# A change to a kernel

A Trainium2 kernel in Tile. Each change is traced through the code before it is run; then its result is given, and at the end why.

## The inputs

From the reference program:

~~~python
D_MODEL = 1024
BATCH = 1
SEQ = 256
DEPTH = 2
N_A = DEPTH // 2
N_B = DEPTH - N_A
CONV_WIDTH = 31
N_HEADS = 8
HEAD_DIM = 64
V_DIM = 2 * HEAD_DIM
QK_WIDTH = 2 * N_HEADS * HEAD_DIM
V_WIDTH = N_HEADS * V_DIM
N_BUCKETS = 32
MAX_DISTANCE = 128
Q_BLOCK = 128
N_EXPERTS = 16
N_GROUPS = 4
EXPERTS_PER_GROUP = N_EXPERTS // N_GROUPS
TOP_K = 2
D_EXPERT = 512
ALPHA = (2.0 * DEPTH) ** 0.25
BETA = (8.0 * DEPTH) ** -0.25
LN_EPS = 1e-5
DEPTH_2 = 1
ATTN_HEADS = 8
ATTN_KV_GROUPS = 2
IDX_HEADS = 4
IDX_DIM = 64
TOPK_MAX = 256
NUM_BUCKETS = 32
HGRN_HEADS = 4
HGRN_DIM = 128
HGRN_CHUNK = 64
CONV_W = 512
CONV_K = 3
D_FF = 4 * D_MODEL
ATTN_W = ATTN_HEADS * HEAD_DIM
KV_W = ATTN_KV_GROUPS * HEAD_DIM
HGRN_W = HGRN_HEADS * HGRN_DIM
N_BRANCH = 3
EPS = 1e-6
SPLITS = (ATTN_W, KV_W, KV_W,
          IDX_HEADS * IDX_DIM, IDX_DIM, IDX_HEADS,
          HGRN_W, HGRN_W, HGRN_W, HGRN_W,
          CONV_W, CONV_W, CONV_W,
          N_BRANCH * D_MODEL)
def setup_inputs(seed=0):
    out = dict(first_inputs(seed))
    for name, value in second_inputs(seed + 1).items():
        if name != "x":
            out[name + "_2"] = value
    return out
def setup_inputs(seed=0):
    import zlib
    import numpy as np
    out = dict(_drawn_inputs(seed))
    spreads = {}
    factors = {'b_subln_g': 2.743,
     'q_norm_g_2': 8.0,
     'k_norm_g_2': 8.0,
     'hgrn_norm_g_2': 8.0,
     'ln_mlp_g_2': 3.355}
    for name, (base, spread) in spreads.items():
        noise = np.random.default_rng([zlib.crc32(name.encode()), seed]).standard_normal(out[name].shape)
        drawn = base * np.exp(spread * noise) if base else spread * noise
        out[name] = __import__('jax').numpy.asarray(drawn.astype(out[name].dtype))
    for name, factor in factors.items():
        out[name] = (out[name] * factor).astype(out[name].dtype)
    return out
~~~

## The kernel

This version passes the check below. Parts that the changes do not touch are left out, as marked.

~~~python
import math
from contextlib import ExitStack, contextmanager
import numpy as np
import concourse.bass as bass
import concourse.tile as tile
from concourse import mybir
from concourse._compat import with_exitstack
from concourse.bass import ds
from concourse.masks import make_identity
F32 = mybir.dt.float32
F32R = mybir.dt.float32r
BF16 = mybir.dt.bfloat16
I32 = mybir.dt.int32
AF = mybir.ActivationFunctionType
OP = mybir.AluOpType
AX = mybir.AxisListType
PSUM = bass.MemoryType.PSUM
P = 128
T = 256
D = 1024
# ... lines 21 to 39 left out
PLAN = ("f1 q0 q1 f0 K0 Q0 s0 s1 t0 c0 r0 c2 t1 g0 g1 i0 t2 t3 t4 r1 g2 r2 g3 t5 r3 c1 r4 r5 c3 t6 t7 r6 i1 r7 g4 h0 "
        "c5 c4 i2 h1 h2 g10 r8 g11 g5 r9 g6 i3 r10 r11 r12 g8 g9 h3 g7 h4")
TQ, TB = 4, 8
class Weights:
    def __init__(self, kernel, srcs, depth):
        self.kernel, self.srcs, self.depth = kernel, srcs, depth
        self.loaded, self.parts, self.splits = [], [], 0
# ... lines 47 to 53 left out
        self.loaded.append(u)
    def split(self):
        nc = self.kernel.nc
        i, half = divmod(self.splits, 2)
        u = self.loaded[i]
        k, m = u.shape[1] // 2, u.shape[2]
        src = u[:, half * k:half * k + k]
# ... lines 61 to 67 stand in the diff
        self.splits += 1
    def split_to(self, n):
        while self.splits < min(2 * len(self.srcs), n):
            while len(self.loaded) < min(len(self.srcs), self.splits // 2 + self.depth):
                self.load()
            self.split()
class Kernel:
# ... lines 75 to 81 left out
    def fresh(self):
        self.x = [[self.consts.tile([P, 512], F32, name="x", tag="x", bufs=4) for _ in range(2)] for _ in range(2)]
# ... lines 84 to 110 left out
    def rows(self, src, kind=""):
        k, n = src.shape[0] // P, src.shape[1]
        assert k * n <= UNIT
        t = self.unit([k, n], kind=kind)
        self.nc.sync.dma_start(t, src.rearrange("(k p) n -> p k n", p=P))
# ... lines 116 to 121 left out
        first = c.tile([P, P + NPC], F32, name="first")
# ... lines 123 to 133 left out
        self.before, o = second[:, o:o + 16], o + 16
# ... lines 135 to 149 left out
        for _ in range(n):
# ... lines 151 to 169 left out
    def small(self, c, lp):
        nc, tmp = self.nc, c.tile([P, 256], F32, name="tmp", tag="hh", bufs=3)
# ... lines 172 to 174 left out
        nc.vector.tensor_reduce(lr[:, 0:2], ll, axis=AX.X, op=OP.add)
# ... lines 176 to 178 left out
        nc.vector.tensor_scalar(nlam, nlam, -LAM0, None, op0=OP.add)
        self.lb = self.consts.tile([P, 2, 4], F32, name="lb2")
        self.gain2 = self.consts.tile([P, 2, KD], F32, name="gain2")
        for i, n in enumerate(("ln_ffn_g", "ln_ffn_b")):
            nc.vector.tensor_mul(self.gain2[:, i], self.param(n, KD, KD), self.param("ln_mix_g_2", 0, KD))
        low, one, lna, ln1, gap = lb[:, 2], lb[:, 3], lb[:, 4], self.lb[:, 0], self.lb[:, 1]
# ... lines 185 to 190 left out
        nc.vector.tensor_scalar(one, low, -1.0, 1.0, op0=OP.mult, op1=OP.add)
# ... lines 192 to 197 left out
    def router(self, onesm):
        nc, c = self.nc, self.c
        g, b = (self.param(n, 0, 16).rearrange("p (l k) -> p l k", l=2)[:, :, :, None].to_broadcast([P, 2, KD, NE])
                for n in ("ln_mix_g", "ln_mix_b"))
        rw = self.rw[:, None].to_broadcast([P, 2, KD, NE])
# ... lines 203 to 206 left out
        for i, v in enumerate((self.rwg, t)):
            nc.vector.tensor_reduce(r[:, :, i], v.rearrange("p l k e -> p l e k"), axis=AX.X, op=OP.add)
# ... lines 209 to 211 left out
    def route_half(self, t, h, yT, banks):
# ... lines 213 to 215 left out
        self.nc.scalar.copy(yT[:, 4 * h:4 * h + 4, t * P:(t + 1) * P], b)
# ... lines 217 to 238 left out
                    nc.tensor.transpose(b[:, k], self.piece(t, kk + k), self.ident)
                nc.vector.tensor_copy(xT[:, kk:kk + 4, t * P:(t + 1) * P], b)
        return xT
    def feat(self, out, w, c0, x):
        self.feats([(out, w, c0)], x)
    def feats(self, products, x):
# ... lines 245 to 258 stand in the diff
        for k, (h, l) in enumerate(w):
            for i, (xi, wi) in enumerate(((0, h), (0, l), (1, h))):
                nc.tensor.matmul(out, x[k0 + k][:, xi, r], wi[:, cols], start=bool(start and k + i == 0),
                                 stop=bool(stop and k == n - 1 and i == 2))
    def run(self, jobs, ahead=2):
        w, n = self.mixer, 0
        for blocks, fn in jobs:
# ... lines 266 to 274 stand in the diff
    def proj(self, shape=(P, 512)):
        return self.bank(shape, name="pr", tag="pr", bufs=4)
    def work(self, shape=(P, 512)):
        return self.bank(shape, name="wk", tag="wk", bufs=4)
    def rsqrt(self, pool, out, *args, **kw):
        for _ in self.rsqrt_steps(pool, out, *args, **kw):
            pass
        return out
    def rsqrt_steps(self, pool, out, v, eps, n, scale=1.0, sub=None, tags=None):
        nc = self.nc
        n, bufs = ([n], 2) if isinstance(n, int) else (list(n), 1)
# ... lines 286 to 293 left out
        half, neg, q, y = *s[:3], i[:, 1].bitcast(F32)
        if sub is None:
            yield nc.vector.tensor_scalar(half, v, 0.5 * scale, 0.5 * eps, op0=OP.mult, op1=OP.add)
        else:
            yield nc.vector.scalar_tensor_tensor(half, v, eps, sub, op0=OP.add, op1=OP.subtract)
# ... lines 299 to 301 left out
        yield nc.vector.tensor_scalar(i[:, 1], i[:, 0], -1.0, float(0x5EF75A86), op0=OP.mult, op1=OP.add)
        for k in range(3):
# ... lines 304 to 308 left out
            dst = out if k == 2 else s[3]
            yield nc.vector.scalar_tensor_tensor(dst, q, 1.5, y, op0=OP.add, op1=OP.mult)
            y = dst
    def spread(self, gb, layer):
        for i, name in enumerate(("ln_ffn_g", "ln_ffn_b")):
            self.nc.gpsimd.dma_start(gb[:, i], self.bcast_rows(self.a[name][layer]))
    def moments(self, pool, src):
        nc, n, out = self.nc, len(src[0]), []
        for _ in src:
            out.append([pool.tile(s, F32, name=name, tag=name + str(n), bufs=2)
                        for name, s in (("st", [P, n, 6]), ("mv", [P, 2]), ("lrs", [P, 1]))])
        def stats(h0=0, h1=n):
            for h in range(h0, h1):
                for (st, _, _), v in zip(out, src):
                    nc.vector.bn_stats(st[:, h], v[h])
        def steps():
            for st, mv, _ in out:
                nc.vector.bn_aggr(mv, st)
            for _ in zip(*[self.rsqrt_steps(pool, rs, mv[:, 1:2], LN_EPS, 1) for _, mv, rs in out]):
                pass
        return [(mv[:, 0:1], rs, mv[:, 1:2]) for _, mv, rs in out], stats, steps
    def normalized(self, pool, src, moments):
        nc = self.nc
        ((m0, r0, _), (m1, r1, sh)), stats, steps = moments
        with self.tc.manual_schedule(engines={nc.vector.engine}):
# ... lines 334 to 336 left out
            for h in range(2):
                nc.vector.tensor_scalar(self.x[0][h], src[0][h], m0, r0, op0=OP.subtract, op1=OP.mult)
                self.tc.keep_in_program_order(nc.scalar.activation(self.x[1][h], src[1][h], AF.Identity, scale=r1, bias=sh))
    def features(self, out, k0, gain, bias=None, tmp=None):
        nc = self.nc
        for kk in range(0, len(out), 2):
            b, both = self.work((P, 2, T)), tmp and tmp()
# ... lines 344 to 346 left out
            for k in range(2):
# ... lines 348 to 352 left out
                v, c, late = both[:, k], bias(k0 + kk + k), self.tc.keep_in_program_order
# ... lines 354 to 379 left out
    def conv(self):
        nc, a = self.nc, self.a
        with self.phase("cv") as c:
# ... lines 383 to 392 left out
            def glu(ct):
                if ct % 2 == 0:
                    wts[1], wts[0] = self.unit([KD, T], kind="g"), self.unit([KD, T], kind="g")
                    n = P if ct == 0 else T
                    for c0 in range(0, T, n):
                        for j in (1, 0):
                            src = w1[:, j * D + ct * P + c0:j * D + ct * P + c0 + n]
# ... lines 400 to 414 left out
                for q in range(4):
                    for j in range(TQ):
                        dst, src = xs[ct][32 * j:32 * j + 32, q], hp[ct][32 * q:32 * q + 32, j:j + n]
# ... lines 418 to 452 left out
            raw, w2, late = {}, {}, self.tc.keep_in_program_order
# ... lines 454 to 554 left out
    def route(self, c, then):
# ... lines 556 to 561 left out
        pr = c.tile([P, 8, 6], F32, name="pr")
        gs = c.tile([P, 2, 4], F32, name="gs")
        gm, gq = tile_("gm", 1), tile_("gq", 4)
        gt, eq = (c.tile([P, 8, 4, 4], F32, name=n, tag="hh", bufs=3) for n in ("gt", "eq"))
        cnt = c.tile([P, 8, 4], F32, name="cnt")
        si, sj = s4[:, :, :, None].to_broadcast([P, 8, 4, 4]), s4[:, :, None, :].to_broadcast([P, 8, 4, 4])
        before = self.before[:, None, :].to_broadcast([P, 8, 16]).rearrange("p a (i j) -> p a i j", j=4)
# ... lines 569 to 589 left out
        for n, parts in enumerate((((self.upper, 0),), ((self.ones, 0), (self.upper, 1)), ((self.ones, 0), (self.ones, 1)))):
            for i, (m, t) in enumerate(parts):
                nc.tensor.matmul(rk[:, n], m, mask[:, t], start=i == 0, stop=i == len(parts) - 1)
        most = c.tile([P, 2], I32, name="most")
# ... lines 594 to 604 left out
    def expert_rows(self, layer, e, kk, kind=""):
        w = self.unit([2, 2, FE], kind=kind)
        for j, name in enumerate(("moe_w_gate", "moe_w_up")):
            src = self.a[name][layer][e][kk * P:(kk + 2) * P]
# ... lines 609 to 614 left out
    def moe(self, layer):
# ... lines 616 to 618 left out
        with self.phase("moe") as c:
# ... lines 620 to 652 left out
            parts, xT = [(t, d) for t in range(2) for d in range(2)], {}
# ... lines 654 to 710 left out
                hs[e] = c.tile([P, 256], F32, name="hh", bufs=3)
# ... lines 712 to 722 left out
            def add(p, d, stop=False):
# ... lines 724 to 742 left out
            def last_rows(p, w):
                for n in range(2):
                    yield
                    for j in range(0, 4, 2):
                        for i in range(2):
                            src = wd[2 * p + i][:, n * 512:n * 512 + 512].rearrange("(k p) n -> p k n", p=P)
# ... lines 749 to 815 left out
    def overflow(self, c, layer, gate, slot, most, acc, x, gain, bias, then):
# ... lines 817 to 824 left out
        with tc.If(n > CAP):
# ... lines 826 to 828 left out
            for k in range(KD):
# ... lines 830 to 840 left out
                nc.scalar.activation(xT[k], b, AF.Identity, scale=gain[:, k:k + 1], bias=bias[:, k:k + 1])
            with tc.For_i(0, NE, 1) as e:
                col = c.tile([P, 2], F32, name="ocol")
                nc.vector.tensor_copy(col, over[:, :, ds(e, 1)].rearrange("p t o -> p (t o)"))
                with tc.For_i(0, FE // P, 1) as f:
                    b = self.bank(name="ogu", tag="gu", bufs=2)
                    for j, name in enumerate(("moe_w_gate", "moe_w_up")):
                        for i in range(2):
                            w = c.tile([P, 4, P], F32, name="ow", tag="xg", bufs=4)
                            src = a[name][layer].rearrange("e r (f n) -> e f r n", n=P)[ds(e, 1), ds(f, 1), i * 512:i * 512 + 512]
                            nc.gpsimd.dma_start(w, src.rearrange("o v (k p) n -> p (o v k) n", p=P))
# ... lines 852 to 857 left out
                    for d in range(2):
                        w = c.tile([P, 512], F32, name="owd", tag="xg", bufs=4)
                        src = a["moe_w_down"][layer].rearrange("e (f p) n -> e f p n", p=P)[ds(e, 1), ds(f, 1), :, d * 512:d * 512 + 512]
                        nc.gpsimd.dma_start(w, src.rearrange("o v p n -> p (o v n)"))
                        for t in range(2):
# ... lines 863 to 865 left out
                            nc.scalar.copy(ys, y)
                            nc.vector.scalar_tensor_tensor(acc[t][d], ys, col[:, t:t + 1], acc[t][d],
                                                           op0=OP.mult, op1=OP.add)
            then()
    def toeplitz(self, t, d, h):
        src = bass.AP(tensor=d.tensor, offset=d.offset + P * 384 * h + 127, ap=[[383, P], [P * 384, t.shape[1]], [1, T]])
        return self.nc.gpsimd.dma_start(t, src)
# ... lines 873 to 877 left out
    def attention(self):
        nc, a = self.nc, self.a
        with self.phase("at") as c:
            xk = [u[:, k] for u in [self.unit([4, 2, T], F32R, "X") for _ in range(2)] for k in range(4)]
            gb = c.tile([P, 2, D], F32, name="gb", tag="pp")
# ... lines 883 to 886 left out
            def affine(i):
                if not i:
                    for pr in range(4):
                        bias.append(c.tile([P, 2, T], F32, name="bias", tag="bias", bufs=4))
                        self.tc.keep_in_program_order(self.toeplitz(bias[pr], self.biases[0], 2 * pr))
# ... lines 892 to 894 left out
                for t, h in ((0, 0), (0, 1), (1, 0), (1, 1))[2 * i - 4:max(2 * i - 2, 0)]:
                    s, x = slice(h * 512, h * 512 + 512), self.x[t][h]
                    self.tc.keep_in_program_order(nc.vector.tensor_mul(x, x, gb[:, 0, s]))
                    nc.gpsimd.tensor_add(x, x, gb[:, 1, s])
                if i == 3:
                    self.dump("x2")
            sg = c.tile([P, 1], F32, name="sg")
            nc.vector.tensor_scalar(sg, self.param("b_subln_g"), 1.0 - LAM0, None, op0=OP.mult)
            pps, bias = [], []
            kq, vb, ot, v = {}, {}, [], {}
# ... lines 905 to 917 stand in the diff
                    pps.append(c.tile([P, 8, 3 * P], F32, name="pp", tag="pp"))
                pp, sb = pps[0], [self.work((P, 3 * P)) for _ in range(2)]
                for i in (1, 0):
                    for hh in range(2):
                        r = slice(hh * 64, hh * 64 + 64)
                        nc.tensor.matmul(sb[hh][:, (0 if i else T):(T if i else 3 * P)], kq[s, pr][r, 1, i * P:(i + 1) * P],
                                         kq[s, pr][r, 0, :P * (i + 1)], start=True, stop=True)
                p = c.tile([P, 2, 3 * P], F32, name="p", bufs=2) if s else pp[:, 2 * pr:2 * pr + 2]
                sm = c.tile([P, 2, 2, 2], F32, name="sm", bufs=2)
                tiles = [(i, p[:, :, T * (1 - i):T * (1 - i) + P * (i + 1)]) for i in (1, 0)]
                for i, q in tiles:
                    for hh in range(2):
                        nc.vector.scalar_tensor_tensor(q[:, hh], sb[hh][:, (0 if i else T):(T if i else 3 * P)], 0.125,
                                                       bias[pr][:, hh, P * (1 - i):], op0=OP.mult, op1=OP.add)
                    nc.vector.tensor_reduce(sm[:, i, :, 0], q, axis=AX.X, op=OP.max, negate=True)
                    for hh in range(2):
                        nc.scalar.activation(q[:, hh], q[:, hh], AF.Exp, bias=sm[:, i, hh, 0:1], accum_out=sm[:, i, hh, 1:2])
# ... lines 935 to 945 stand in the diff
                    h, b = 2 * pr + hh, self.work((P, 3 * P))
                    for j in range(3):
                        nc.tensor.transpose(b[:, j * P:(j + 1) * P], pp[:, h, j * P:(j + 1) * P], self.ident)
                    nc.scalar.copy(pp[:, h], b)
            def values(s, half):
                def run(w):
                    if not half:
                        vb[s] = [self.proj() for _ in range(2)]
                    for t in range(2):
                        self.tokm(vb[s][t], xk, t, w, 4 * half, not half, half)
                        if half:
                            v[t, s] = c.tile([P, 4, P], F32, name="v", tag="bias", bufs=4)
                            nc.scalar.copy(v[t, s], vb[s][t].rearrange("p (h d) -> p h d", d=P))
                return [None], run
            def means():
                oT = [self.unit([4, 2, T], F32R, "O") for _ in range(2)]
                pp = pps[0]
                ot.extend(u[:, k] for u in oT for k in range(4))
                ob, on, rs = {}, {}, {}
                for i in range(2):
                    ss = c.tile([P, 2, 4], F32, name="ss", bufs=2)
                    rs[i] = c.tile([P, 2, 4], F32, name="rso", bufs=2)
                    for s in range(2):
                        b = ob[i, s] = self.work((P, 4, P))
                        for hh in range(4):
                            h = 4 * s + hh
                            for j in range(i + 1):
                                at = pp[:, h, j * P:(j + 1) * P] if i else pp[:, h, T:]
                                nc.tensor.matmul(b[:, hh], at, v[j, s][:, hh], start=j == 0, stop=j == i)
                        on[i, s] = c.tile([P, 4, P], F32, name="on", tag="kq" if i else "p", bufs=4 if i else 2)
                        for hh in range(4):
                            nc.scalar.activation(on[i, s][:, hh], b[:, hh], AF.Square, accum_out=ss[:, s, hh:hh + 1])
                    self.rsqrt(c, rs[i], ss, LN_EPS, (2, 4), 1.0 / P)
                    for s in range(2):
                        nc.vector.tensor_mul(on[i, s], ob[i, s], rs[i][:, s, :, None].to_broadcast([P, 4, P]))
                for i in range(2):
                    for s in range(2):
                        tb = self.work((P, 4, P))
                        for hh in range(4):
                            nc.tensor.transpose(tb[:, hh], on[i, s][:, hh], self.ident)
# ... lines 986 to 989 left out
            def out(h):
                def run(*w):
                    for t in range(2):
                        b = self.proj()
# ... lines 994 to 996 left out
                        nc.vector.scalar_tensor_tensor(xs, xs, ALPHA, b, op0=OP.mult, op1=OP.add)
# ... lines 998 to 1001 left out
            def load():
                g.append(c.tile([P, KD, T], F32, name="yT", tag="pp"))
            jobs, order = [((), turned)], [(j, half) for half in range(2) for j in range(2)]
            for i, (j, half) in enumerate(order):
# ... lines 1006 to 1018 left out
    def w_in(self, c0, n, k0=0, k1=KD):
        return self.a["w_in_2"][0][k0 * P:k1 * P, c0:c0 + n]
    def index(self, c, hT, r):
# ... lines 1022 to 1026 left out
        iqT = c.tile([P, 2, T], F32, name="iqT", tag="p", bufs=2)
# ... lines 1028 to 1031 left out
        sq = c.tile([P, 128], F32, name="ksq", tag="cs", bufs=2)
        ak = []
        self.kT2 = kT
        def keys(half):
            def run(w):
                if not half:
                    ak.extend(self.proj((P, 324)) for _ in range(2))
                for t in range(2):
# ... lines 1040 to 1046 stand in the diff
                nc.scalar.mul(self.v2[:, t], ak[t][:, 128:256].rearrange("p (g d) -> p g d", g=2), r[:, 0, t:t + 1])
                nc.scalar.mul(iw[:, t], ak[t][:, 320:324], r[:, 1, t:t + 1])
                for g in range(2):
                    nc.scalar.activation(sq[:, :64], ak[t][:, 64 * g:64 * g + 64], AF.Square, scale=r[:, 0, t:t + 1],
                                         accum_out=ks[:, t, 0, g:g + 1])
            self.rsqrt(c, ks[:, :, 1], ks[:, :, 0], EPS, (2, 2), 1.0 / 64)
            nc.vector.tensor_mul(ks[:, :, 1], ks[:, :, 1], r[:, 0, :, None].to_broadcast([P, 2, 2]))
            for t in range(2):
                k2 = ak[t][:, :128].rearrange("p (g d) -> p g d", g=2)[:, :, None, :].to_broadcast([P, 2, 2, 64])
# ... lines 1056 to 1062 stand in the diff
            b, b2 = self.work((P, 2, T)), self.work((P, T))
            for g in (2, 0, 1):
                for t in range(2):
                    nc.tensor.transpose((b2 if g == 2 else b[:, g])[:, t * P:(t + 1) * P],
                                        kn[:, t, g].rearrange("p a d -> p (a d)"), self.ident)
            nc.scalar.copy(kT[:, 2], b2)
            nc.scalar.mul(kT[:, 0:2], b, gqk)
        def scores(i):
            n, o = P * (i + 1), T * (1 - i)
            sc = sel[:, o:o + n]
            bs = [self.work((P, 2, n)) for _ in range(2)]
            for m in range(2):
                for hh in range(2):
                    r = slice(hh * 64, hh * 64 + 64)
                    nc.tensor.matmul(bs[hh][:, m], iqT[r, m, i * P:(i + 1) * P], kT[r, 2, :n], start=True, stop=True)
            for hh in range(2):
                rl = c.tile([P, 2, n], F32, name="rl", tag="bias", bufs=2)
                nc.scalar.activation(rl, bs[hh], AF.Relu)
                for m in range(2):
                    h = 2 * m + hh
                    if h == 0:
                        nc.vector.tensor_scalar(sc, rl[:, m], iw[:, i, 0:1], None, op0=OP.mult)
                    else:
                        nc.vector.scalar_tensor_tensor(sc, rl[:, m], iw[:, i, h:h + 1], sc, op0=OP.mult, op1=OP.add)
            nc.vector.tensor_add(sc[:, n - P:], sc[:, n - P:], self.caus)
        def choose(r):
            tiles = sel[:, :T], sel[:, T:]
            for i, sc in enumerate(tiles):
                nc.vector.max(m8[:, i], sc)
            for i, sc in enumerate(tiles):
# ... lines 1093 to 1097 left out
    def dsa(self, c, hT, r):
# ... lines 1099 to 1104 left out
        def queries(half):
            def run(w):
                if not half:
                    aq.extend(self.proj() for _ in range(2))
                for t in range(2):
                    self.tokm(aq[t], hT, t, w, 4 * half, not half, half)
                if half:
                    for t in range(2):
                        nc.scalar.activation(qn[:, t], aq[t], AF.Square, scale=r[:, 0, t:t + 1])
                        nc.vector.tensor_reduce(rq[:, t, 0], qn[:, t].rearrange("p (h d) -> p h d", d=64), axis=AX.X, op=OP.add)
                    self.rsqrt(c, rq[:, :, 1], rq[:, :, 0], EPS, (2, 8), 1.0 / 64)
                    nc.vector.tensor_mul(rq[:, :, 1], rq[:, :, 1], r[:, 0, :, None].to_broadcast([P, 2, 8]))
                    for t in range(2):
                        nc.vector.tensor_mul(qn[:, t].rearrange("p (h d) -> p h d", d=64),
                                             aq[t].rearrange("p (h d) -> p h d", d=64),
                                             rq[:, t, 1, :, None].to_broadcast([P, 8, 64]))
            return [[self.w_in(0, 512, 4 * half, 4 * half + 4)]], run
        def turn():
            for t in range(2):
# ... lines 1124 to 1126 left out
                nc.scalar.copy(aqT[:, :, t * P:(t + 1) * P], b)
        def biases(pr):
            b = bs[pr] = c.tile([P, 2, 3 * P], F32, name="bias", tag="bias", bufs=2)
            self.toeplitz(b[:, :, :T], self.biases[1], 2 * pr)
            nc.gpsimd.tensor_add(b[:, :, T:], b[:, :, P:T], self.sel[:, None, T:].to_broadcast([P, 2, P]))
            nc.gpsimd.tensor_add(b[:, :, :T], b[:, :, :T], self.sel[:, None, :T].to_broadcast([P, 2, T]))
        def scores(pr):
            if pr == 0:
                biases(0)
            if pr < 3:
                biases(pr + 1)
            p[pr] = c.tile([P, 2, 3 * P], F32, name="p", bufs=2)
            sm = c.tile([P, 2, 2, 2], F32, name="sm", bufs=2)
            sb = [self.work((P, 3 * P)) for _ in range(2)]
            for hh in range(2):
                r = slice(hh * 64, hh * 64 + 64)
                for i in (1, 0):
                    nc.tensor.matmul(sb[hh][:, (0 if i else T):(T if i else 3 * P)], aqT[r, pr, i * P:(i + 1) * P],
                                     self.kT2[r, pr // 2, :P * (i + 1)], start=True, stop=True)
            for hh in range(2):
                nc.vector.tensor_add(p[pr][:, hh], sb[hh], bs[pr][:, hh])
            for i in (1, 0):
                q = p[pr][:, :, T * (1 - i):T * (1 - i) + P * (i + 1)]
                nc.vector.tensor_reduce(sm[:, i, :, 0], q, axis=AX.X, op=OP.max, negate=True)
                for hh in range(2):
                    nc.scalar.activation(q[:, hh], q[:, hh], AF.Exp, bias=sm[:, i, hh, 0:1], accum_out=sm[:, i, hh, 1:2])
            nc.vector.reciprocal(sm[:, :, :, 1], sm[:, :, :, 1])
            for i in (1, 0):
                q = p[pr][:, :, T * (1 - i):T * (1 - i) + P * (i + 1)]
                nc.vector.tensor_mul(q, q, sm[:, i, :, 1:2].to_broadcast([P, 2, P * (i + 1)]))
        def values(pr):
            g = pr // 2
            yb = self.work((P, T))
            pT = []
            for hh in range(2):
                tb = self.work((P, 3 * P))
                for j in range(3):
                    nc.tensor.transpose(tb[:, j * P:(j + 1) * P], p[pr][:, hh, j * P:(j + 1) * P], self.ident)
                pT.append(c.tile([P, 3 * P], F32, name="pT", bufs=2))
                nc.scalar.copy(pT[hh], tb)
            for i in range(2):
                for j in range(i + 1):
                    for hh in range(2):
                        at = pT[hh][:, j * P:(j + 1) * P] if i else pT[hh][:, T:]
                        nc.tensor.matmul(yb[hh * 64:hh * 64 + 64, i * P:(i + 1) * P], self.v2[:, j, g], at,
                                         start=j == 0, stop=j == i)
            self.parts(y[:, pr], yb)
# ... lines 1174 to 1179 left out
    def hgrn(self, c, hT, r, rT):
        nc = self.nc
        W = [P, 4, T]
        ln1, gap = self.lb[:, 0], self.lb[:, 1]
        pre, suf, kk, q, iv, sg = (c.tile(W, F32, name=n) for n in ("pre", "suf", "kk", "hq", "iv", "hsg"))
        at = c.tile([P, 2, 4, P], F32, name="hat")
        levels = c.tile([P, 7, P], mybir.dt.uint8, name="levels")
        nc.gpsimd.dma_start(levels, self.a["levels"])
        cross = c.tile([P, 4, P], F32, name="cross")
# ... lines 1189 to 1208 stand in the diff
            nc.scalar.activation(e, z, AF.Abs)
            nc.scalar.activation(e, e, AF.Exp, scale=-1.0)
            nc.scalar.activation(l1, e, AF.Ln, bias=1.0)
            nc.vector.scalar_tensor_tensor(kk, z, 0.0, l1, op0=OP.max, op1=OP.add)
            nc.vector.scalar_tensor_tensor(pre, z, 0.0, l1, op0=OP.min, op1=OP.subtract)
            for h in range(4):
                nc.scalar.activation(kk[:, h], kk[:, h], AF.Exp, scale=-1.0, bias=ln1[:, h:h + 1])
                nc.vector.tensor_scalar(e[:, h], pre[:, h], -1.0, gap[:, h:h + 1], op0=OP.mult, op1=OP.add)
        def forget():
            e, l1 = tmp
            nc.scalar.activation(l1, e, AF.Abs)
            nc.scalar.activation(l1, l1, AF.Exp, scale=-1.0)
            nc.scalar.activation(l1, l1, AF.Ln, bias=1.0)
            nc.vector.scalar_tensor_tensor(e, e, 0.0, l1, op0=OP.max, op1=OP.add)
            for h in range(4):
                nc.vector.scalar_tensor_tensor(pre[:, h], pre[:, h], ln1[:, h:h + 1], e[:, h], op0=OP.add, op1=OP.add)
            nc.gpsimd.memset(suf, 0.0)
        def diagonal():
            for t in range(2):
                b = self.work((P, 4, P))
                for h in range(4):
                    r = slice(t * P, (t + 1) * P)
                    nc.tensor.matmul(b[:, h], kk[:, h, r], q[:, h, r], start=True, stop=True)
                nc.vector.tensor_mul(at[:, t], b, self.ident[:, None, :].to_broadcast([P, 4, P]))
# ... lines 1233 to 1235 left out
        def factors(lv):
# ... lines 1237 to 1240 left out
            if lv == 0:
                nc.scalar.copy(half(x, 0, m), half(kk, 0, m))
# ... lines 1243 to 1245 left out
            if lv < 7:
                n = 4 * T // (2 * m)
                nc.gpsimd.tensor_add(half(suf, 0, m), half(suf, 0, m),
                                     half(pre, 1, m)[:, :, m - 1:m].to_broadcast([P, n, m]))
                nc.gpsimd.tensor_add(half(pre, 1, m), half(pre, 1, m),
                                     half(pre, 0, m)[:, :, m - 1:m].to_broadcast([P, n, m]))
        def level(lv):
            x = xs[lv]
            for t in range(2 if lv < 7 else 1):
                b = self.work((P, 4, P))
                r = slice(t * P, (t + 1) * P)
                for h in range(4):
                    nc.tensor.matmul(b[:, h], x[:, h, r], x[:, h, r if lv < 7 else slice(P, T)], start=True, stop=True)
                if lv < 7:
                    nc.vector.copy_predicated(at[:, t], levels[:, lv, None, :].to_broadcast([P, 4, P]), b)
                else:
                    nc.scalar.copy(cross, b)
        def inputs(half):
            def run(w):
                if not half:
                    hi.extend(self.proj() for _ in range(2))
# ... lines 1267 to 1271 left out
        def norm(t):
# ... lines 1273 to 1279 left out
            for h in range(4):
                nc.scalar.activation(on[:, h], o[:, h], AF.Square, scale=r[:, 0, t:t + 1], accum_out=ss[:, t, 0, h:h + 1])
            self.rsqrt(c, ss[:, t, 1], ss[:, t, 0], EPS, 4, 1.0 / P)
            nc.vector.tensor_scalar(ss[:, t, 1], ss[:, t, 1], r[:, 0, t:t + 1], None, op0=OP.mult)
            nc.vector.tensor_mul(on, o, ss[:, t, 1, :, None].to_broadcast([P, 4, P]))
            return on
        def gated(t, on):
# ... lines 1287 to 1292 left out
            nc.scalar.copy(y[:, t, :, 0], yt)
# ... lines 1294 to 1303 left out
        return (y, [feats(1604, suf, m) for m in range(2)], (self.block2_blocks(), queries),
                [inputs(i) for i in range(2)] + [feats(2628, sg, m) for m in range(2)],
                [decay, forget, diagonal, lambda: factors(0)] + [lambda lv=lv: step(lv) for lv in range(8)] + [last])
    def short_conv(self, c, hT, rT):
        nc = self.nc
        u = c.tile([P, 4, T + 2], F32, name="cu")
        cc = c.tile([P, 4, T], F32, name="cc")
        y = c.tile([P, 4, 2, T], F32R, name="yc")
        nc.gpsimd.memset(u[:, :, 0:2], 0.0)
        def block(part, half):
# ... lines 1314 to 1329 stand in the diff
                                nc.vector.tensor_scalar(cc[:, m], u[:, m, :T], wk, None, op0=OP.mult)
                            else:
# ... lines 1332 to 1338 stand in the diff
    def gates(self, c, hT, r):
        nc = self.nc
        g, b = {}, {}
        def block(br, h, half):
            def run(w):
                if br not in g:
                    g[br] = c.tile([P, 2, D], F32, name="gt", tag="gt", bufs=3)
                if not half:
                    b[br, h] = [self.proj() for _ in range(2)]
# ... lines 1348 to 1353 left out
    def mix(self, c, g, ys, r):
        nc, a = self.nc, self.a
        mT, o = [], {}
        def up(br, name, h):
            def run(w):
                s = slice(h * 512, h * 512 + 512)
                if h == 0:
                    nc.scalar.activation(g[br], g[br], AF.Sigmoid)
                for t in range(2):
                    b = self.proj()
# ... lines 1364 to 1372 left out
        def turn(h):
# ... lines 1374 to 1376 left out
            for k in range(4 * h, 4 * h + 4):
# ... lines 1378 to 1380 left out
                self.parts(mT[k], b)
        def down(h, half):
            def run(w):
                if not half:
                    o[h] = [self.proj() for _ in range(2)]
# ... lines 1386 to 1393 left out
    def mlp(self, c):
# ... lines 1395 to 1397 left out
        def half(h):
# ... lines 1399 to 1401 left out
            if h:
                acc.extend([self.work() for _ in range(2)] for _ in range(2))
        def squares():
            for t in range(2):
                s = c.tile([P, 2, 512], F32, name="msq", tag="hx", bufs=2)
                for h in range(2):
                    nc.scalar.activation(s[:, h], self.x[t][h], AF.Square, accum_out=m[:, 4 + 2 * h + t:5 + 2 * h + t])
            nc.vector.tensor_add(m[:, 0:2], m[:, 4:6], m[:, 6:8])
            nc.vector.tensor_scalar(m[:, 2:4], m[:, 0:2], 1.0 / D, EPS, op0=OP.mult, op1=OP.add)
            nc.vector.reciprocal(m[:, 2:4], m[:, 2:4])
        def up(f):
# ... lines 1413 to 1423 stand in the diff
            def run(w):
                for t in range(2):
                    for h in range(2):
                        self.tokm(acc[t][h], [r[f][:, k] for k in range(2)], t, w, 0, f == 0, f == n - 1, slice(h * 512, h * 512 + 512))
            return [[a["w_mlp_down_2"][0][f * 256:f * 256 + 256, :]]], run
        def finish():
            o = a["out"][0].rearrange("(t p) d -> p t d", p=P)
            for t in range(2):
                for h in range(2):
                    s = slice(h * 512, h * 512 + 512)
                    x = self.x[t][h]
                    nc.vector.scalar_tensor_tensor(x, acc[t][h], m[:, 2 + t:3 + t], x, op0=OP.mult, op1=OP.add)
# ... lines 1436 to 1447 left out
    def block2(self):
        with self.phase("b2") as c:
# ... lines 1450 to 1459 left out
            rT = c.tile([P, 2, T], F32, name="rmsT")
            def affine():
                sq = c.tile([P, 2, D], F32, name="sq", tag="gt", bufs=3)
                for t in range(2):
                    for h in range(2):
                        s, x = slice(h * 512, h * 512 + 512), self.x[t][h]
# ... lines 1466 to 1468 left out
                for h in range(2):
                    for t in range(2):
                        s = slice(h * 512, h * 512 + 512)
                        nc.scalar.activation(sq[:, t, s], self.x[t][h], AF.Square, accum_out=r[:, 2 + h, t:t + 1])
# ... lines 1473 to 1475 left out
                nc.vector.tensor_copy(sq[:, 0, :T].rearrange("p (t n) -> p t n", t=2), r[:, 0, :, None].to_broadcast([P, 2, P]))
# ... lines 1477 to 1479 left out
                nc.scalar.copy(rT[:, 0], b)
                nc.scalar.activation(rT[:, 1], b, AF.Square)
# ... lines 1482 to 1484 left out
            yh, hf, hq, hig, rec = self.hgrn(c, hT, r, rT)
            yc, conv = self.short_conv(c, hT, rT)
            g, gates = self.gates(c, hT, r)
            def dumps():
                for name, y in (("y_attn", ya), ("y_hgrn", yh), ("y_conv", yc)):
                    if name in self.dbg:
                        d = c.tile([P, 4, T], F32, name="dmp", tag="hx", bufs=2)
                        for k in range(4):
                            for t in range(2):
                                r = slice(t * P, t * P + P)
                                src = y[:, t, k] if name == "y_hgrn" else y[:, k, :, r]
                                self.nc.vector.tensor_add(d[:, k, r], src[:, 0].bitcast(F32), src[:, 1].bitcast(F32))
# ... lines 1497 to 1521 left out
    first = [np.eye(P, dtype=f)] + [twice(v[n]).reshape(-1, P).T for n in PARAMS]
# ... lines 1523 to 1585 left out
~~~

## The check

Each version is built for the chip and then run in the instruction-level simulator with its race detector on. The run must end, and the outputs must be finite and agree with the reference within bounds. A version can fail by a data race, a semaphore race, a deadlock, NaN or inf, wrong values, a read of memory that it has not written, or a refusal by the build. The simulator fills memory that was never written with NaN and refuses most reads of bytes that still belong to an earlier tile. Tile gives a tile its slot at its first write; tiles of one tag take their slots in the order in which the code first writes them, while other ready work may be reordered; a deadlock over slots is found when the kernel is built. The race detector takes semaphore waits and drains, with what follows from them, as order. Queue order serves between TensorE's matmuls and transposes, except in the row-tile case below; on another engine it does not order a compute instruction's write after an earlier compute instruction's read, whatever the distance. It also counts as data races, when nothing orders them, two engines on one PSUM bank and 32-partition quadrant, reads included; two matmuls from different row tiles of one tiling mode into one bank and quadrant; and two Pool instructions in which different Q7 cores both read or both write the same 16 partitions, the cores being counted from each operand's start partition. A wait on an engine's compute instruction covers its earlier compute instructions. Most reads of SBUF or PSUM bytes last written under another tensor's name are refused, padding included.

## Change 1, to the kernel above

~~~diff
--- before.py
+++ after.py
@@ -61,7 +61,7 @@
         t = self.kernel.unit([2, k, m], F32R, kind="W")
         late = self.kernel.tc.keep_in_program_order if self.splits < 6 else lambda i: i
         late(nc.scalar.copy(t[:, 0], src))
-        late((nc.gpsimd if self.splits % 4 == 3 and self.splits > 3 else nc.vector).tensor_sub(t[:, 1], src, t[:, 0].bitcast(F32)))
+        late(nc.vector.tensor_sub(t[:, 1], src, t[:, 0].bitcast(F32)))
         if half == 0:
             self.parts.append([])
         self.parts[i] += [(t[:, 0, j], t[:, 1, j]) for j in range(k)]
@@ -245,14 +245,8 @@
         nc, kd = self.nc, len(x)
         for k in range(kd):
             for out, w, c0 in products:
-                s = slice(c0, c0 + P)
-                def rest():
-                    nc.tensor.matmul(out[:, T:], w[k][1][:, s], x[k][:, 0], start=False, stop=False)
-                if k:
-                    rest()
-                nc.tensor.matmul(out, w[k][0][:, s], x[k].rearrange("p i t -> p (i t)"), start=k == 0, stop=k == kd - 1)
-                if not k:
-                    rest()
+                for i, (wi, xi) in enumerate(((0, 0), (0, 1), (1, 0))):
+                    nc.tensor.matmul(out, w[k][wi][:, c0:c0 + P], x[k][:, xi], start=k + i == 0, stop=k == kd - 1 and i == 2)
     def tokm(self, out, x, t, w, k0=0, start=True, stop=True, cols=slice(None)):
         nc, n = self.nc, len(w)
         r = slice(t * P, (t + 1) * P)
@@ -266,9 +260,6 @@
             w.split_to(2 * (n + len(blocks)) + ahead)
             fn(*w.parts[n:n + len(blocks)])
             n += len(blocks)
-    def both(self, out, b):
-        self.nc.scalar.copy(out, b[:, T:])
-        self.nc.vector.tensor_add(out, out, b[:, :T])
     def parts(self, y, src):
         self.nc.scalar.copy(y[:, 0], src)
         self.nc.vector.tensor_sub(y[:, 1], src, y[:, 0].bitcast(F32))
@@ -905,13 +896,11 @@
             def project(s, j, half):
                 def run(w):
                     for m in range(2):
-                        b, i = self.proj(), (s, 2 * half + m)
+                        b, i = self.proj((P, T)), (s, 2 * half + m)
                         self.feat(b, w, m * P, xk)
                         if i not in kq:
                             kq[i] = c.tile([P, 2, T], F32, name="kq", tag="kq", bufs=4)
-                        o = kq[i][:, j]
-                        nc.scalar.copy(o, b[:, T:])
-                        nc.vector.tensor_add(o, o, b[:, :T])
+                        nc.scalar.copy(kq[i][:, j], b)
                 return [None], run
             def scores(s, pr):
                 if not pps:
@@ -935,11 +924,14 @@
                 nc.vector.reciprocal(sm[:, :, :, 1], sm[:, :, :, 1])
                 if s:
                     nc.vector.tensor_scalar(sm[:, :, :, 1], sm[:, :, :, 1], self.nlam, None, op0=OP.mult)
+                d = pp[:, 2 * pr:2 * pr + 2]
                 for i, q in tiles:
-                    nc.vector.tensor_mul(q, q, sm[:, i, :, 1:2].to_broadcast([P, 2, P * (i + 1)]))
-                if s:
-                    d = pp[:, 2 * pr:2 * pr + 2]
-                    nc.gpsimd.tensor_add(d, d, p)
+                    if not s:
+                        nc.vector.tensor_mul(q, q, sm[:, i, :, 1:2].to_broadcast([P, 2, P * (i + 1)]))
+                        continue
+                    for hh in range(2):
+                        o = d[:, hh, T * (1 - i):T * (1 - i) + P * (i + 1)]
+                        nc.vector.scalar_tensor_tensor(o, q[:, hh], sm[:, i, hh, 1:2], o, op0=OP.mult, op1=OP.add)
             def turn(pr):
                 pp = pps[0]
                 for hh in range(2):
@@ -1040,7 +1032,7 @@
                     self.tokm(ak[t], hT, t, w, 4 * half, not half, half)
             return [[self.w_in(512, 256, 4 * half, 4 * half + 4), self.w_in(1024, 68, 4 * half, 4 * half + 4)]], run
         def queries(w):
-            b = [self.proj() for _ in range(2)]
+            b = [self.proj((P, T)) for _ in range(2)]
             for m in range(2):
                 self.feat(b[m], w, m * P, hT)
             for t in range(2):
@@ -1056,7 +1048,7 @@
                 nc.vector.tensor_mul(kn[:, t, 0:2], k2, ks[:, t, 1, :, None, None].to_broadcast([P, 2, 2, 64]))
                 nc.scalar.mul(kn[:, t, 2], ak[t][:, 256:320][:, None, :].to_broadcast([P, 2, 64]), r[:, 0, t:t + 1])
             for m in range(2):
-                self.both(iqT[:, m], b[m])
+                nc.scalar.copy(iqT[:, m], b[m])
         def turn():
             nc.vector.scalar_tensor_tensor(gqk, self.param("q_norm_g_2"), 0.125, self.param("k_norm_g_2"),
                                            op0=OP.mult, op1=OP.mult)
@@ -1189,20 +1181,18 @@
         y = c.tile([P, 2, 4, 2, P], F32R, name="yh")
         ss = c.tile([P, 2, 2, 4], F32, name="hss")
         hi, tmp = [], []
-        def feats(c0, dst, m, scale=True):
+        def feats(c0, dst, m):
             def run(w):
                 for j in range(2):
-                    b, o = self.proj(), dst[:, 2 * m + j]
+                    b = self.proj((P, T))
                     self.feat(b, w, j * P, hT)
-                    self.both(o, b)
-                    if scale:
-                        nc.vector.tensor_mul(o, o, rT[:, 0])
+                    nc.vector.tensor_mul(dst[:, 2 * m + j], b, rT[:, 0])
             return [[self.w_in(c0 + 256 * m, 256)]], run
         def queries(*w):
-            b = [self.proj() for _ in range(4)]
+            b = [self.proj((P, T)) for _ in range(4)]
             self.feats([(b[2 * m + j], w[m], j * P) for m in range(2) for j in range(2)], hT)
             for j in range(4):
-                self.both(q[:, j], b[j])
+                nc.scalar.copy(q[:, j], b[j])
         def decay():
             tmp.extend(c.tile(W, F32, name="hx", tag="hx", bufs=2) for _ in range(2))
             z, (e, l1) = suf, tmp
@@ -1314,16 +1304,13 @@
             def run(w):
                 for j in range(2):
                     m = 2 * half + j
-                    b = self.proj()
+                    b = self.proj((P, T))
                     self.feat(b, w, j * P, hT)
                     if part == 0:
-                        self.both(cc[:, m], b)
-                        nc.vector.tensor_mul(cc[:, m], cc[:, m], rT[:, 1])
+                        nc.vector.tensor_mul(cc[:, m], b, rT[:, 1])
                         continue
-                    s = c.tile([P, T], F32, name="cs", bufs=2)
-                    self.both(s, b)
                     if part == 1:
-                        nc.vector.tensor_mul(u[:, m, 2:], cc[:, m], s)
+                        nc.vector.tensor_mul(u[:, m, 2:], cc[:, m], b)
                         for k in range(3):
                             wk = self.param("conv_w_2", 4 * k + m)
                             if k == 0:
@@ -1332,7 +1319,8 @@
                                 nc.vector.scalar_tensor_tensor(cc[:, m], u[:, m, k:k + T], wk, cc[:, m],
                                                                op0=OP.mult, op1=OP.add)
                     else:
-                        nc.vector.tensor_mul(s, cc[:, m], s)
+                        s = c.tile([P, T], F32, name="cs", bufs=2)
+                        nc.vector.tensor_mul(s, cc[:, m], b)
                         self.parts(y[:, m], s)
             return [[self.w_in((3652, 4164, 3140)[part] + 256 * half, 256)]], run
         return y, [block(part, half) for part in range(3) for half in range(2)]
@@ -1413,11 +1401,10 @@
             def run(w):
                 r[f] = c.tile([P, 2, 2, T], F32R, name="mr", tag="hx", bufs=2)
                 for j in range(2):
-                    b = self.proj()
+                    b = self.proj((P, T))
                     self.feat(b, w, j * P, hT)
                     s = c.tile([P, T], F32, name="ms", tag="cs", bufs=2)
-                    self.both(s, b)
-                    nc.vector.scalar_tensor_tensor(s, s, 0.0, s, op0=OP.max, op1=OP.mult)
+                    nc.vector.scalar_tensor_tensor(s, b, 0.0, b, op0=OP.max, op1=OP.mult)
                     self.parts(r[f][:, j], s)
             return [[a["w_mlp_up_2"][0][:, f * 256:f * 256 + 256]]], run
         def down(f):
~~~

### Trace

1. Hunks in order.
- `split`: the `tensor_sub` on `t[:, 1]` always goes to the Vector engine. The kind "W" is unchanged.
- `feats`: the 512-column product and `rest()` become three 256-column matmuls per k.
- `both` is deleted.
- `project`: `proj((P, T))`, then one Scalar copy into `kq[i][:, j]`.
- attention `scores`: for s=1 the scaling and the Pool add become `scalar_tensor_tensor` into `d`.
- index `queries`, hgrn `feats` and `queries`: `proj((P, T))`, with a direct copy or a multiply by `rT[:, 0]`.
- `short_conv`: `cc`, `u` and `s` are multiplied directly from `b`. Tag "cs" is used only in part 2.
- mlp `up`: `scalar_tensor_tensor(s, b, 0.0, b, ...)`, with `b` from `proj((P, T))`.

2. `split`. Pool previously took splits 7, 11, 15 and so on; those now go to Vector. Operands are `src` (F32 SBUF) and `t[:, 0].bitcast(F32)` (SBUF), both starting at partition 0. The Scalar copy writes `t[:, 0]` first, and Tile tracks that dependency. Nothing else reads the choice of engine. Closed.

3. `feats` accumulation. With kd=8, k=0, i=0: `start=k + i == 0` is true, product w0·x0 over all 256 columns. Then i=1 gives w0·x1 and i=2 gives w1·x0, both accumulating. At k=3 all three accumulate. At k=7, i=2, `stop` is true. The old code put w0·x0 in columns 0..255 and w0·x1 + w1·x0 in columns 256..511, and `both` added the halves. The sum is the same up to rounding. Could a start clear another open group? In hgrn `queries`, four groups interleave over k. Each `proj` tile is 256·4 = 1024 bytes padded to one 2 KiB bank, and "pr" has bufs=4, so there are four banks and each start clears only its own bank. Operands are `[P, 128]` and `[P, 256]`, the latter within the 512-column limit.

4. Readers of the narrower tile. `self.feat` callers printed are `project`, index `queries`, hgrn `feats`, `short_conv` and mlp `up`; hgrn `queries` calls `feats`. All now pass `(P, T)`. Every printed call of `both` is removed too. Calls in left-out lines cannot be seen and are not guessed at.

5. Attention `scores`. For s=0, `p` is `pp[:, 2 * pr:2 * pr + 2]`, scaled in place. For s=1, `p` is its own "p" tile. Tile i=1: `q` is columns 0..255 and `o` is `d[:, hh, 0:256]`. Tile i=0: columns 256..383 in both. Does `d` hold s=0's data by then? The old Pool add read the same `d`, so the producer is unchanged. The scalar `sm[:, i, hh, 1:2]` is `[P, 1]` F32, already multiplied by `self.nlam`; result `q·sm + o` equals the old scale then add. Both tensor inputs are in SBUF from partition 0. In-place output over `o` is element for element. Values agree.

6. Removed copies. `kq[i][:, j]`, `iqT[:, m]` and `q[:, j]` each get one Scalar write of all 256 columns. hgrn `feats` computes `b * rT[:, 0]`, one PSUM and one SBUF input. The dropped `scale` argument is given by neither printed call, `feats(1604, suf, m)` nor `feats(2628, sg, m)`.

7. `short_conv`. Part 0 writes `cc[:, m]` from `b` and `rT[:, 1]`. Part 1 reads `cc` and `b` into `u[:, m, 2:]`, then the taps rewrite `cc`. Part 2 writes `s` before `self.parts` reads it. Each multiply has exactly one PSUM operand. Fewer "cs" tiles means fewer waits on that tag, whose bufs stay at 2.

8. mlp `up`. Before, `both` moved the product to SBUF and the instruction read `s` twice, from SBUF. Now `nc.vector.scalar_tensor_tensor(s, b, 0.0, b, op0=OP.max, op1=OP.mult)` has `b` as in0 and as in1, and `b` is a `proj` bank in PSUM. Does naming the same tile twice help? The Trainium skill's PSUM page allows a VectorE instruction at most one tensor input from PSUM; given two, the second reads as zeros with no error. Its exceptions are pointer scalars and the MATCH_VALUE_LOAD pairs. Here 0.0 is an immediate, and both `b` operands are full tensors, so neither exception applies.

9. Consequence. On the chip max(b, 0)·0 = 0, so `s` is zero for every f and j, `r[f]` is zero, `acc` is zero, and `finish` adds nothing to `x`: the whole MLP branch would be lost. The old `both` copied one half through Scalar before adding the other, which keeps every Vector instruction to one PSUM input; every other printed Vector instruction does as well. This operand pair is fixed when the instruction is built, so a refusal would precede any value. The Trainium skill does not say whether the builder tests it.

10. Weighing. The accumulation, bank use, attention sum and convolution hold. The two-PSUM-input instruction in `up` breaks a stated operand rule on every schedule. The forecast is a refusal at build. If the builder lets it through and the zero read is modelled, wrong values follow; it passes only if neither enforces the rule.

Verdict before the run: the build refuses it (chance of passing: 27 in 100).

### Result

The version was refused by the build.

~~~text
AssertionError: scalar_tensor_tensor: in0 and in1 cannot both be in PSUM; an instruction reads at most one non-scalar input from PSUM (copy one to SBUF first)
  line 1550, in build: k.block2()
  line 1494, in block2: self.run(jobs)
  line 261, in run: fn(*w.parts[n:n + len(blocks)])
  line 1407, in run: nc.vector.scalar_tensor_tensor(s, b, 0.0, b, op0=OP.max, op1=OP.mult)
~~~

## Trying a fix

Step 8 found it: at line 1407, in mlp `up`, the message's in0 and in1 are both `b`, the `proj` bank in PSUM. One of the two reads has to come from SBUF. No other printed Vector instruction of the change takes two PSUM tensors.

~~~diff
--- before.py
+++ after.py
@@ -1405,5 +1405,6 @@
                     self.feat(b, w, j * P, hT)
                     s = c.tile([P, T], F32, name="ms", tag="cs", bufs=2)
-                    nc.vector.scalar_tensor_tensor(s, b, 0.0, b, op0=OP.max, op1=OP.mult)
+                    nc.scalar.copy(s, b)
+                    nc.vector.scalar_tensor_tensor(s, s, 0.0, b, op0=OP.max, op1=OP.mult)
                     self.parts(r[f][:, j], s)
             return [[a["w_mlp_up_2"][0][:, f * 256:f * 256 + 256]]], run
~~~

The Scalar copy puts the product into `s`; the Vector instruction then has one PSUM input and still gives max(b, 0)·b. Its read of `s` waits for the copy, so the two engines cannot meet on the bank of `b`. No tile is added and the "cs" slots keep their size. The refusal came before scheduling, so a slot deadlock or an unseen caller of the changed helpers could still show, but the remaining steps hold. Chance of passing: 88 in 100.

The patched version passed the check.

The run confirms that with `b` copied to `s` first, the version builds and agrees with the reference within bounds; the patched version was not run on a chip. The patch cures the fault: the `up` instruction now has one PSUM input. It gives up one of the change's two direct reads of `b` there, and adds one Scalar copy per product; the other read of `b` stays. The other hunks passed together, and no run tested one alone.

## Why change 1 failed

The rule that decides the case is on the Trainium skill's PSUM page: a VectorE instruction may take at most one tensor input from PSUM. The builder enforces it when the instruction is traced, and the same tile named twice counts as two inputs. Before the change, `self.both(s, b)` left the product in the SBUF tile `s`, and the instruction read only that.

On a chip. The build refuses this version, so no program exists and nothing reaches a chip.

The trace in hindsight. The forecast of a refusal was right. Step 8 decided it, by counting both uses of `b` against the limit.

Step 9 left open whether the builder tests the operand pair; the message settles that it does, before any value exists. The fall-back of wrong values in steps 9 and 10 was therefore never reached, and was not run.

The patched version keeps the code of steps 2, 3, 5, 6 and 7: the `tensor_sub` of `split` always on Vector, the three 256-column matmuls, the attention sum in `d`, the direct Scalar copies and the convolution. Its pass supports them together. Step 4 left open callers in left-out lines; none showed up as a failure in the patched version.

To carry over. When a change removes an evacuation copy and feeds a PSUM bank straight to a Vector instruction, count the tensor inputs of that instruction in PSUM: the same tile named twice counts as two, while a pointer scalar does not count. A squaring form such as max(b, 0)·b is one place where this arises; two different PSUM tiles break the rule in the same way.
